# A change to a kernel

A Trainium2 kernel in Tile. Each change is traced through the code before it is run; then its result is given, and at the end why.

## The inputs

From the reference program:

~~~python
D_MODEL = 2048
BATCH = 1
SEQ = 512
DEPTH = 1
CHUNK = 64
D_RWKV = D_MODEL // 2
D_HGRN = D_MODEL - D_RWKV
RWKV_HEAD = 64
RWKV_HEADS = D_RWKV // RWKV_HEAD
DECAY_RANK = max(32, int(round(1.8 * D_RWKV ** 0.5 / 32)) * 32)
A_RANK = max(32, int(round(1.8 * D_RWKV ** 0.5 / 32)) * 32)
VRES_RANK = max(32, int(round(1.3 * D_RWKV ** 0.5 / 32)) * 32)
HGRN_EXPAND = 128
HGRN_HEADS = D_HGRN // HGRN_EXPAND
HGRN_HEAD_V = D_HGRN // HGRN_HEADS
RWKV_COLS = 4 * D_RWKV + DECAY_RANK + A_RANK
HGRN_COLS = 4 * D_HGRN
IN_COLS = RWKV_COLS + HGRN_COLS
ALPHA = (2 * DEPTH) ** 0.25
BETA = (8 * DEPTH) ** -0.25
LN_EPS = 1e-5
GN_EPS = 64e-5
RMS_EPS = 1e-5
LB_FLOOR = 1e-30
kernel_name = "rwkv7_hgrn2_parallel_deepnorm"
~~~

The reference program's inputs, by name, type and shape:

~~~text
x: float32 [1, 512, 2048]
w_in: float32 [1, 2048, 8320]
shift_mu: float32 [1, 4224]
w_decay0: float32 [1, 1024]
w_decay_up: float32 [1, 64, 1024]
a0: float32 [1, 1024]
a_up: float32 [1, 64, 1024]
k_k: float32 [1, 1024]
k_a: float32 [1, 1024]
r_k: float32 [1, 1024]
ln_x_w: float32 [1, 1024]
ln_x_b: float32 [1, 1024]
v_mix0: float32 [0, 1024]
v_mix_down: float32 [0, 1024, 32]
v_mix_up: float32 [0, 32, 1024]
lb_logits: float32 [1, 1024]
g_norm_w: float32 [1, 1024]
w_out: float32 [1, 2048, 2048]
ln_w: float32 [1, 2048]
ln_b: float32 [1, 2048]
~~~

## The kernel

This version passes the check below. Parts that the changes do not touch are left out, as marked.

~~~python
import math
import concourse.bass as bass
import concourse.tile as tile
from concourse import mybir
from concourse._compat import with_exitstack
F32 = mybir.dt.float32
F32R = mybir.dt.float32r
U8 = mybir.dt.uint8
AF = mybir.ActivationFunctionType
ALU = mybir.AluOpType
AX = mybir.AxisListType
PSUM = bass.MemoryType.PSUM
P = 128
T = 512
D = 2048
KT = D // P
DR = 1024
NPAIR = 8
NHEAD = 8
C = 64
NCH = T // C
LEVELS = (1, 2, 4, 8, 16)
MASKS = len(LEVELS) + 2
DECAY = math.exp(-0.5)
ALPHA = 2.0 ** 0.25
LN_EPS = 1e-5
GN_EPS = 64e-5
RMS_EPS = 1e-5
HALF = 1024
# ... lines 30 to 44 left out
def _last_quarters():
    o = [(2, 0)] + [(d, n + 3 - d) for n in range(13) for d in (2, 3)]
    return o + [(2, 14), (2, 15), (3, 13), (3, 14), (3, 15)]
SETS = {AF.Sigmoid: ("sigmoid",), AF.Tanh: ("exp", "sigmoid"), AF.Exp: ("exp",), AF.Ln: ("ln",)}
class Plan:
    AFTER = {"pe": 0.2, "act": 0.145, "dve": 0.13, "pool": 0.06, "dma": 0.0, None: 0.1}
    TO_PE = 0.12
    HOLD = {"whole": 0.6, "narrow": 0.6}
    TURN = 0.215
    REST = 1.5
    LEAD = -0.35
    SLACK = 0.6
    BURST, WITHIN = 68, 3.0
    EARLY = 0.5
    def __init__(self, room):
        self.clock = {"pe": 0.0, "dve": 0.0, "act": 0.0, "pool": 0.0, "sp": 0.0, "dma": 0.0}
        self.table = None
        self.mode, self.rest = ("main",), 0.0
        self.queues, self.waiting, self.hurry = [], {}, False
        self.ready, self.busy, self.banks = {}, {}, set()
        self.short = []
        self.room = room
        self.slots = {tag: [(0, 0.0)] * n for tag, n in room.items()}
        self.count, self.used = 0, {}
    def start(self, e, op):
        t = 0.0
        for r in op.reads:
            t = max(t, self.seen(r, e))
            if r in self.banks:
                t = max(t, self.done(r, e))
        for w in op.writes:
            t = max(t, self.done(w, e))
        return t
    def done(self, name, e):
        x, by = self.busy.get(name, (0.0, e))
        return (0.0 if e == "pe" else x) if by == e else x + self.AFTER[by]
    def seen(self, name, e):
        x, by = self.ready.get(name, (-1.0, None))
        if by == e == "pe":
            return x
        return x + self.AFTER[by] + (self.TO_PE if e == "pe" else 0.0)
    def turn(self, mode):
        return self.TURN if self.tiled(mode) != self.tiled(self.mode) else 0.0
    def tiled(self, mode):
        return mode if mode[0] == "narrow" else "whole"
    def best(self, op):
        c = []
        for e, cost, f in op.ways:
            if op.table and self.table not in op.table:
                cost += 1.3
            r = self.start(e, op)
            s = max(r, self.clock[e]) + (self.turn(op.mode) if e == "pe" else 0.0)
            c.append((s + cost, s, r, e, f))
        return min(c, key=lambda x: x[0])
    def issue(self, op, way=None):
        end, s, r, e, f = way or self.best(op)
        f()
        if e == "pe":
            self.mode = op.mode
            if op.mode[0] == "narrow":
                self.rest = end + self.REST
                self.short.append(end)
        if op.table and self.table not in op.table:
            self.table = op.table[0]
        self.clock[e] = end
        self.count += 1
        for x in op.reads + op.writes:
            self.used[x] = self.count
        for w in op.writes:
            self.ready[w] = (end, e)
            self.busy[w] = (end, e)
        for x in op.reads:
            if self.busy.get(x, (0.0, e))[0] <= end:
                self.busy[x] = (end, e)
    def room_for(self, n):
        since = self.clock["pe"] - self.WITHIN
        while self.short and self.short[0] < since:
            self.short.pop(0)
        return not self.short or len(self.short) + n <= self.BURST
    def fetched(self, tile, size):
        self.clock["dma"] = max(self.clock["dma"], self.clock["sp"]) + size * 128 / 360e3
        self.ready[tile.tensor.name] = (self.clock["dma"] + 1.8, "dma")
    def queue(self):
        self.queues.append([])
        return self.queues[-1]
    def add(self, queue, gen):
        queue.append([gen, None, False, 0])
    def free(self, tag, n=1):
        return len(self.slots[tag]) >= n
    def step(self, th):
        now = self.clock["pe"]
        gen, item, held = th[:3]
        if not held:
            item = next(gen, StopIteration)
            if item is StopIteration:
                th[0] = None
                return True
            th[1:3] = item, True
        if callable(item):
            if not item():
                return False
            th[3] = getattr(item, "batch", th[3])
        else:
            way = self.best(item)
            end, s, r, e, f = way
            if e == "pe":
                if th[3] and item.mode[0] == "narrow":
                    if not self.room_for(th[3]):
                        return False
                if r > now + self.LEAD or not self.worth(item, now):
                    return False
            elif s > now + self.SLACK or r > max(self.clock[e], now) + self.EARLY:
                return False
            self.issue(item, way)
            if item.mode[0] == "narrow":
                th[3] = 0
        th[2] = False
        return True
    def worth(self, op, now):
        if op.mode[0] == "narrow" and self.mode[0] != "narrow" and now < self.rest:
            return False
        if self.hurry or self.mode[0] != "main" or op.mode[0] == "main":
            return True
        self.waiting.setdefault(id(op), (now, op))
        kept = [t for t, o in self.waiting.values() if o.mode[0] == op.mode[0]]
        if len(kept) == 1 and now < kept[0] + self.HOLD[op.mode[0]]:
            return False
        self.waiting.clear()
        return True
    def pump(self):
        moved, again = False, True
        while again:
            again = False
            for q in self.queues:
                while q and self.step(q[0]):
                    moved = True
                    again = self.mode[0] != "main"
                    if q[0][0] is None:
                        q.pop(0)
        return moved
    def until(self, test):
        idle = 0
        while not test():
            if self.pump():
                idle = 0
            else:
                self.clock["pe"] += 0.05
                idle += 1
                if idle > 4000:
                    raise RuntimeError("no thread can go on")
    def run(self, gen):
        for item in gen:
            if callable(item):
                self.until(item)
            else:
                self.issue(item)
class Op:
    def __init__(self, ways, reads, writes, table=None, mode=("whole",)):
        def key(ap):
            return getattr(ap, "tensor", ap).name
        self.ways, self.table, self.mode = ways, table, mode
        self.reads, self.writes = [key(a) for a in reads], [key(a) for a in writes]
@with_exitstack
def mixer_kernel(ctx, tc, head, x_r, w_all, par, up, ln_wb, consts, hmask, out):
    nc = tc.nc
    pe, sc_e, dve, pool = nc.tensor, nc.scalar, nc.vector, nc.gpsimd
    cpool = ctx.enter_context(tc.tile_pool(name="cpool", bufs=1))
    spool = ctx.enter_context(tc.tile_pool(name="spool", bufs=1))
    ppool = ctx.enter_context(tc.tile_pool(name="ppool", bufs=1, space=PSUM))
    dpool = ctx.enter_context(tc.tile_pool(name="dpool", bufs=1, space=bass.MemoryType.DRAM))
    ctx.enter_context(tc.manual_schedule())
    uid = [0]
    def nm(s):
        uid[0] += 1
        return f"{s}{uid[0]}"
    PBUFS = {"main": 4, "mix": 4}
    BUFS = {"t": 18, "q4": 6, "big": 1, "inv": 2, "ia": 1, "g": 4, "wr": 2, "wh": 3, "wl": 3, "pf": 1,
            "pc": 4, "up": 1, "uph": 1, "mv": 4, "rs": 8, "zz": 2, "bd": 4, "sm": 2, "ksq": 3, "tot": 4, "nr": 2}
    plan = Plan({**BUFS, **PBUFS})
    tags = {}
    def st(tag, shape, dt=F32):
        return spool.tile(shape, dt, tag=tag, name=nm(tag), bufs=BUFS[tag])
    def take(tag, shape=(P, T), dt=F32):
# ... lines 228 to 231 left out
        if tag in PBUFS:
            t = ppool.tile(list(shape), dt, tag=tag, name=nm(tag), bufs=PBUFS[tag])
            plan.banks.add(t.tensor.name)
        else:
            t = st(tag, list(shape), dt)
        name = t.tensor.name
        plan.busy[name] = (slot[1], None)
        tags[name] = tag
        return t
    def drop(*tiles):
        for t in tiles:
            name = t.tensor.name
            plan.slots[tags.pop(name)].append((plan.used.get(name, plan.count), plan.busy[name][0]))
    def room(**need):
        return lambda: all(plan.free(tag, n) for tag, n in need.items())
    def has(S, *names):
        return lambda: all(n in S for n in names)
    def landed(*tiles, n=0):
        names = [getattr(t, "tensor", t).name for t in tiles]
        def test():
            now = plan.clock["pe"] + plan.LEAD
            if not plan.free("mix") or min(plan.slots["mix"])[1] + 0.15 > now:
                return False
            return all(n in plan.ready and plan.seen(n, "pe") <= now for n in names)
        test.batch = n
        return test
    def send(o, i, cost=0.44):
        nc.sync.dma_start(o, i)
        plan.clock["sp"] = max(plan.clock["sp"], plan.clock["pe"]) + cost
    def size(ap):
        n = 1
        for s in ap.shape[1:]:
            n *= s
        return n
    def mm(o, l, r, start=True, stop=True, cost=None, **kw):
# ... lines 267 to 274 left out
        else:
            cost = n / 600 + 0.005
        return Op([("pe", cost, lambda: pe.matmul(o, l, r, start=start, stop=stop, **kw))], [l, r], [o],
                  mode=("narrow", l.shape[0], 32 if m <= 32 else 64 if m <= 64 else P) if narrow
                  else ("main",) if r.dtype == F32R else ("whole",))
    def tr(o, i):
        return Op([("pe", 0.11, lambda: pe.transpose(o, i, ident))], [i], [o])
    def moved(o, i):
        return 0.1 if o.shape[0] < P else 0.0
    def act_way(o, i, f, scale=1.0, bias=0.0):
        cost = 0.09 + size(o) * 0.00085 + moved(o, i) + (0.06 if isinstance(scale, bass.AP) else 0.0)
        if f == AF.Copy:
            return "act", cost, lambda: sc_e.activation(o, i, f, scale=scale)
        return "act", cost, lambda: sc_e.activation(o, i, f, scale=scale, bias=bias)
    def act(o, i, f, scale=1.0, bias=0.0):
        return Op([act_way(o, i, f, scale, bias)], [i], [o], SETS.get(f))
    def dve_op(reads, o, f, n=None, per=0.00104, base=0.07):
        return Op([("dve", base + (n or size(o)) * per, f)], reads, [o])
    def tt(o, a, b, f=ALU.mult, base=None):
        return dve_op([a, b], o, lambda: dve.tensor_tensor(o, a, b, f),
                      base=base or 0.16 if o.shape[0] < P and size(o) == C and o.tensor.name in tags else 0.07)
    def banked(ap):
        return 0.00104 if ap.tensor.name in plan.banks else 0.00076
    def ts(o, a, s1, s2, f1, f2=None):
        if f2 is None:
            return dve_op([a], o, lambda: dve.tensor_scalar(o, a, s1, None, f1), per=banked(a))
        return dve_op([a], o, lambda: dve.tensor_scalar(o, a, s1, s2, f1, f2), per=banked(a))
    def stt(o, a, s, b, f1, f2):
        return dve_op([a, b], o, lambda: dve.scalar_tensor_tensor(o, a, s, b, f1, f2), per=0.00113,
                      base=0.085 if o.shape[0] == P and size(o) > P else 0.12 if o.shape[0] == P
                      else 0.21 if size(o) == C else 0.165)
    def red(o, i):
        return dve_op([i], o, lambda: dve.tensor_reduce(o, i, AX.X, ALU.add), size(i))
    def cpred(o, m, i):
        return dve_op([i], o, lambda: dve.copy_predicated(o, m, i))
    def dtr(o, i):
        if i.shape[0] == P:
            return dve_op([i], o, lambda: dve.transpose(o, i), per=0.0011, base=0.05)
        return dve_op([i], o, lambda: dve.transpose(o, i), per=0.0019)
    def dve_tt_way(o, a, b, f=ALU.mult):
        return "dve", 0.08 + size(o) * 0.00105, lambda: dve.tensor_tensor(o, a, b, f)
    def pool_tt_way(o, a, b, f=ALU.mult):
        return "pool", 0.1 + size(o) * 0.0029, lambda: pool.tensor_tensor(o, a, b, f)
    def pool_tt(o, a, b, f):
        return Op([pool_tt_way(o, a, b, f)], [a, b], [o])
    def rsqrt(o, i):
        return Op([("pool", {1: 0.5, 4: 1.35, 8: 1.8}[size(o)],
                    lambda: pool.tensor_tensor(o, i, mhalf[:, : size(o)], ALU.pow))], [i], [o])
    def memset(o, v):
        return Op([("pool", 0.1 + size(o) * 0.00083, lambda: pool.memset(o, v))], [], [o])
    def copy(o, i, scale=1.0):
        if scale != 1.0:
            f = lambda: dve.tensor_scalar(o, i, scale, None, ALU.mult)
        else:
            f = lambda: dve.tensor_copy(o, i)
        return Op([act_way(o, i, AF.Copy, scale), ("dve", 0.07 + size(o) * banked(i) + moved(o, i), f)], [i], [o])
    def blocks(t, n):
        return t.rearrange("p (a c j) -> p a c j", a=4, c=n)
    def turned(dst, src, tmp, rows=4):
        far = dpool.tile([P, rows, size(tmp) // rows], F32, tag=nm("far"), name=nm("far"))
        yield dtr(tmp.rearrange("p b c j -> p c b j"), src)
        yield lambda: by_now(tmp)
        yield lambda: plan.clock["sp"] <= plan.clock["pe"] + 0.2
        send(far, tmp.rearrange("p b c j -> p b (c j)"))
        late = 4.2 + max(0, size(tmp) - T) * 0.002
        there = plan.busy[tmp.tensor.name] = (plan.clock["sp"] + late, "dma")
        for b in range(rows):
            yield lambda: there[0] <= plan.clock["pe"] and plan.clock["sp"] <= plan.clock["pe"] + 0.2
            send(dst(b).rearrange("i a c j -> i a (c j)"), far[:, b].rearrange("(a i) x -> i a x", a=4))
        plan.ready[dst(0).tensor.name] = (plan.clock["sp"] + late, "dma")
    splits = plan.queue()
    evacs = plan.queue()
    def split(hi, lo, raw):
        yield act(hi, raw, AF.Copy)
        yield tt(lo, raw, hi.bitcast(F32), ALU.subtract)
    def wide(tag):
        return spool.tile([P, T], F32R, tag=tag, name=nm(tag), bufs=KT)
    xh, xl = [wide("xh") for _ in range(KT)], [wide("xl") for _ in range(KT)]
    raws, parts = {}, {}
    FIRST = 3
    nhead = 2 * FIRST
    nload = w_all.shape[0] + nhead
    QT = HALF // 2
    def load(j):
        if j < nload:
            raws[j] = st("wr", [P, HALF])
            send(raws[j], w_all[j - nhead])
            plan.fetched(raws[j], 4 * HALF)
    last_parts = 2 * nload - 2 * KT
    whole_parts, over, ring = set(), {}, []
    def ready(i, home=None):
        if i < 2 * nload and i not in parts:
            parts[i] = home() if home else tuple(st(t, [P, QT], F32R) for t in ("wh", "wl"))
            if not home:
                ring.append(i)
                before = ring[-1 - BUFS["wh"]] if len(ring) > BUFS["wh"] else -1
                for t in parts[i]:
                    plan.busy[t.tensor.name] = (over.get(before, 0.0), "pe")
            def run():
                yield from split(*parts[i], raws[i // 2][:, i % 2 * QT : i % 2 * QT + QT])
                whole_parts.add(i)
                if i % 2:
                    load(i // 2 + 2)
            plan.add(splits, run())
    def three(ps, lh, ll, rh, rl, first, last):
        n = size(rh)
        for i, (l, r) in enumerate(((lh, rh), (lh, rl), (ll, rh))):
            plan.clock["pe"] += n / 2400 + 0.0145 + plan.turn(("main",))
            plan.mode = ("main",)
            pe.matmul(ps, l, r, start=first and i == 0, stop=last and i == 2)
            plan.pump()
        if last:
            plan.ready[ps.tensor.name] = plan.busy[ps.tensor.name] = (plan.clock["pe"], "pe")
    def by_now(t):
        n = t.tensor.name
        return n in plan.ready and plan.seen(n, "pe") <= plan.clock["pe"] + plan.LEAD
    def part(i, width):
        ready(i)
        for k in range(len(over), min(i, last_parts)):
            over[k] = plan.clock["pe"]
        hi, lo = parts[i]
        plan.until(lambda: i in whole_parts and by_now(lo))
        return (hi.rearrange("p (k c) -> p k c", c=width), lo.rearrange("p (k c) -> p k c", c=width))
    def main_ps(tags=("main",)):
        def test():
            now = plan.clock["pe"]
            free = [t for t in tags if plan.free(t) and min(plan.slots[t])[1] + 0.15 <= now]
            if not free and plan.free("mix", 3) and sorted(plan.slots["mix"])[0][1] + 0.15 <= now:
                free = ["mix"]
            return free
        plan.until(test)
        return take(min(test(), key=lambda t: min(plan.slots[t])[1]))
# ... lines 407 to 420 left out
    def rows(q, width, lh, ll, fin, order=range(KT), hook=None, tags=("main",)):
        pss = []
        per = QT // width
        for j in range(KT // per):
# ... lines 425 to 427 left out
            for t in range(4):
                if j == 0:
                    pss.append(main_ps(tags)[:, :width])
                if 0 < t < 3:
                    ready(q + j + t)
                sl = slice(t * P, t * P + P)
                for kk in range(per):
                    n = j * per + kk
# ... lines 436 to 440 left out
    def unit(n=1):
        u = nunit[0]
        nunit[0] += n
        return u
    cst = cpool.tile([P, 3 * P + 32], F32, tag="cst", name="cst")
# ... lines 446 to 449 left out
    reset = cpool.tile([P, T], mybir.dt.bfloat16, tag="reset", name="reset")
    ones_r = cpool.tile([P, P], F32R, tag="ones_r", name="ones_r")
    hm = cpool.tile([P, 16 * MASKS], U8, tag="hm", name="hm")
    pr = cpool.tile([P, NPC], F32, tag="pr", name="pr")
    om = cpool.tile([P, 33], F32, tag="om", name="om")
    half = cpool.tile([P, 8, 8], F32, tag="half", name="half")
    mhalf = cpool.tile([P, 8], F32, tag="mhalf", name="mhalf")
    lw = cpool.tile([P, 6, 8], F32, tag="lw", name="lw")
    olb, lbm = lw[:, 4], lw[:, 5]
    HW0, HA0, HKA, HRK, HGW, HGB, HHW, HOKA = range(8)
    def hcol(i, p):
        return half[:, i, p : p + 1]
    def pcol(base, p):
        return pr[:, base + p : base + p + 1]
    def constants():
        raw = st("ksq", [P, T])[:, : 16 * MASKS]
        for t, a in ((pr, par), (cst, consts), (raw, hmask)):
            send(t, a)
            plan.fetched(t, 4 * size(t))
        yield ts(om, pr[:, PC_MU : PC_MU + 33], -1.0, 1.0, ALU.mult, ALU.add)
# ... lines 470 to 474 left out
        yield memset(reset[:, ::C], 0.0)
        yield dve_op([raw], hm, lambda: dve.tensor_copy(hm, raw))
        for q in range(4):
            yield act(ones_r[32 * q : 32 * q + 32], ones_blk[64 * (q % 2) : 64 * (q % 2) + 32], AF.Copy)
    def lower_bounds():
        l = pr[:, PC_LB : PC_LB + 8]
        yield tt(lw[:, 0], l, l, ALU.max)
        yield tt(lw[:, 1], l, lw[:, 0], ALU.subtract)
        yield act(lw[:, 1], lw[:, 1], AF.Exp)
        yield dve_op([lw], lw, lambda: dve.reciprocal(lw[:, 2], lw[:, 1]), 8)
        yield tt(lw[:, 2], lw[:, 2], lw[:, 1])
        yield tt(lw[:, 3], lw[:, 2], lw[:, 2], ALU.subtract)
        yield ts(lw[:, 4], lw[:, 3], -1.0, 1.0, ALU.mult, ALU.add)
        yield ts(lw[:, 5], lw[:, 3], 1e-30, None, ALU.max)
    def chunks(t):
        return t.rearrange("p (c s) -> p c s", s=C)
    asking = [NPAIR + NHEAD // 2]
    def evac_room(n=1):
        return lambda: plan.free("t", n + (4 if asking[0] else 0))
    def shift(ps, col, put):
        def run():
            yield evac_room()
            t = take("t")
            yield act(t, ps, AF.Identity, scale=om[:, col : col + 1])
            yield stt(t[:, 1:], ps[:, : T - 1], pcol(PC_MU, col), t[:, 1:], ALU.mult, ALU.add)
            drop(ps)
            put(t)
        plan.add(evacs, run())
    gated = [None] * KT
    SPILL = (0, 1, 2, 3, 4, 5, 8, 9, 10, 11, 12, 13)
    spill = dpool.tile([len(SPILL), P, T], F32, tag="spill", name="spill")
    def put_gated(k, g):
        gated[k] = g
        if k in SPILL:
            def run():
                yield lambda: by_now(g)
                send(spill[SPILL.index(k)], g)
                drop(g)
            plan.add(stores, run())
    scores = {}
    ups = []
    def next_up():
        if len(ups) < NPAIR:
            upw = take("up", [P, 2, P])
            send(upw, up[len(ups)])
            plan.fetched(upw, 8 * P)
            ups.append(upw)
    hc = [slice(64 * h, 64 * h + 64) for h in range(2)]
    hb = [slice(2 * h, 2 * h + 2) for h in range(2)]
    def halves(t):
        return t.rearrange("p (c a j) -> p c a j", a=2, j=32)
    def paired(f, g):
        for i, t in enumerate((f, g)):
            for h in range(2):
                yield t[32 * h : 32 * h + 32], slice(64 * h + 32 * i, 64 * h + 32 * i + 32)
    def head_sums(f, g, hl):
        own = slice(0, 64)
        yield tt(f[own], f[own], g[own], ALU.add)
        yield act(hl[own], f[own], AF.Copy)
        yield tt(hl[64:128], f[own], hl[own].bitcast(F32), ALU.subtract, 0.15)
    def rwkv_prep(S, p):
# ... lines 536 to 538 left out
        yield room(t=3, q4=2, uph=1, pf=1)
# ... lines 540 to 543 left out
        uph = take("uph", [P, 2, P], F32R)
        yield act(uph, upw, AF.Copy)
        for i, own in enumerate((slice(64, 128), slice(0, 64))):
            yield tt(uph[own, i], upw[own, i], uph[own, i].bitcast(F32), ALU.subtract)
        drop(upw)
        yield has(W, "wa")
        for i, (o, xs, low, h) in enumerate(((sg, wah, wlo, HW0), (a, aah, alo, HA0))):
# ... lines 551 to 555 left out
            yield mm(ps, uph[:, i], low, start=False)
            yield act(o, ps, AF.Tanh, scale=0.5, bias=hcol(h, p))
            drop(ps)
        drop(uph)
        yield Op([act_way(sg, sg, AF.Identity, bias=1.0),
                  ("dve", 0.08 + T * 0.0008, lambda: dve.tensor_scalar(sg, sg, 1.0, None, ALU.add))], [sg], [sg])
        yield Op([("dve", 1.15, lambda: dve.tensor_tensor_scan(sg, reset, sg, 0.0, ALU.mult, ALU.add))],
                 [reset, sg], [sg])
        pf = take("pf", [P, NCH, C + 1])
        yield memset(pf[:, :, 0:1], 1.0)
        yield has(S, "k")
        k = S["k"]
        yield act(kx2, k, AF.Identity, scale=pcol(PC_KK, p))
        yield room(ksq=2)
        sq, hl = take("ksq"), take("ksq", [P, T], F32R)
        sp = pf[:, :, 1:]
        for o, rows_ in paired(sp, chunks(sq)):
            x = chunks(kx2)[rows_]
            yield Op([act_way(o, x, AF.Square), dve_tt_way(o, x, x)], [x], [o])
        yield from head_sums(sp, chunks(sq), chunks(hl))
        drop(sq)
# ... lines 577 to 580 left out
        yield room(ksq=1)
# ... lines 582 to 584 left out
        yield act(rn, rn, AF.Ln)
        yield act(rn, rn, AF.Exp, scale=-0.5)
        yield act(pf[:, :, 1:], chunks(sg), AF.Exp, scale=-DECAY / 2)
        yield act(sg, sg, AF.Exp, scale=DECAY / 2)
        pinv = sg
        S["pc"] = pc = take("pc", [P, NCH])
# ... lines 591 to 594 left out
        yield tt(ar[:, :, :C], chunks(kap), pf[:, :, :C])
        yield stt(kap, a, 1.0, kap, ALU.add, ALU.mult)
        yield stt(bk[:, :, :C], chunks(kap), 0.5, chunks(pinv), ALU.mult, ALU.mult)
        yield ts(a, a, hcol(HKA, p), hcol(HOKA, p), ALU.mult, ALU.add)
        yield tt(k, k, a)
# ... lines 600 to 607 left out
        drop(pf)
        yield stt(r, r, hcol(HRK, p), k, ALU.mult, ALU.mult)
        drop(k)
        S["ar"] = ar
# ... lines 612 to 616 left out
        yield landed(bk, ar, n=16)
# ... lines 618 to 629 left out
    def rwkv_turn(S, bk, r):
        yield room(q4=1)
        tmp = take("q4", [P, NCH, P])
        bk4 = blocks(bk.rearrange("p c f -> p (c f)"), NCH)
        yield from turned(lambda b: bk4[32 * b : 32 * b + 32], bk, blocks(tmp.rearrange("p c f -> p (c f)"), NCH))
        yield act(tmp.rearrange("p c (a j) -> p c a j", j=32), bk4.rearrange("p a c j -> p c a j"), AF.Copy)
        drop(bk)
        S["bk"] = tmp
        yield has(S, "v")
        yield room(ksq=2)
# ... lines 640 to 652 left out
        yield room(zz=1)
        z = take("zz", [P, 4, NCH, 32])
        yield room(ksq=1)
# ... lines 656 to 659 left out
    def folded(SS, sc, far, keep):
# ... lines 661 to 663 left out
        for half, (z, bk) in enumerate(zip(zs, bks)):
# ... lines 665 to 667 left out
            for c in range(NCH // 2):
                for c in (c, c + NCH // 2):
                    i, cs = half * 16 + 2 * c, slice(c * C, c * C + C)
                    up = c >= NCH // 2
                    for h in range(2):
# ... lines 673 to 679 left out
            for h in range(2):
                yield copy(bk[0:64, :, hc[h]], chunks(pb[hc[h]]))
                yield copy(z[0:64, hb[h]].rearrange("p a c j -> p c a j"), halves(pv[hc[h]]), scale=-1.0)
            drop(pv, pb)
            for h in range(2):
                for i, pr_ in enumerate(prs):
                    cs = slice(4 * i, 4 * i + 4)
                    yield copy(sc[0:64, 1, half * 16 + 8 * i + h : half * 16 + 8 * i + 8 : 2], chunks(pr_[hc[h]])[:, cs])
            drop(*prs)
        drop(*keep)
    def outputs(SS, sc):
        yield room(mix=2)
# ... lines 692 to 705 left out
    def rwkv_invert(SS, sc_all, far, keep):
        yield room(inv=2)
# ... lines 708 to 711 left out
        a_i = a_i.rearrange("p (t s) -> p t s", s=32)
        upper = [slice(16 * half + 8, 16 * half + 16) for half in range(2)]
        for half, u in enumerate(upper):
            yield copy(far[1][64:128, 8 * half : 8 * half + 8], sc_all[0:64, 1, u])
        for q in range(2):
            qs = slice(32 * q, 32 * q + 32)
            yield dtr(a_i[qs], sc[qs, :, qs].rearrange("p i t -> p t i"))
        yield memset(a_i.rearrange("p t s -> p (t s)")[:, ::33], 1.0)
# ... lines 720 to 730 left out
        def quarters(prod, *needs):
            yield landed(*needs, n=32)
            pt = take("mix")
            pq = pt.rearrange("p (i f) -> p i f", f=32)
            for j in range(8):
                for g in range(4):
                    yield mm(pq[32 * g : 32 * g + 32, j], *prod(8 * g + j))
            return pt, [pq[32 * g : 32 * g + 32, :8] for g in range(4)]
# ... lines 739 to 749 left out
    def rwkv_scan(SS, sc):
        pcs, ars, bks, zzs, os = ([S[n] for S in SS] for n in ("pc", "ar", "bk", "zz", "o"))
        yield room(bd=4)
        bdss = [[take("bd", [P, P]) for _ in range(2)] for _ in SS]
        def block(ps, h):
            return ps[hc[h], h * 64 : h * 64 + 64]
# ... lines 756 to 760 left out
        for c in range(NCH):
# ... lines 762 to 765 left out
            if c > 0:
# ... lines 767 to 773 left out
                if more:
                    for new, old, pc in zip(news, olds, pcs):
                        yield act(new, old, AF.Copy, scale=pc[:, c : c + 1])
                for px, o in zip(pxs, os):
                    yield copy(o[64 * (c % 2) : 64 * (c % 2) + 64, c // 2], px[64:128, :P])
                    drop(px)
            if more:
# ... lines 781 to 785 left out
                for pd, new, pc in zip(pds, news, pcs):
                    for h in range(2):
                        yield stt(new[hc[h], hc[h]], block(pd, h), pc[hc[h], c : c + 1],
                                  new[hc[h], hc[h]], ALU.mult, ALU.add)
                    drop(pd)
                olds = news
        drop(*ars, *bks, *pcs, *bdss[0], *bdss[1])
    def rwkv_finish(S, p):
        o_all = S["o"]
        yield room(sm=1, ksq=1)
# ... lines 796 to 807 left out
        yield room(ksq=1)
# ... lines 809 to 813 left out
        yield room(g=1, ksq=1)
        g = take("g")
        sz = take("ksq")
        z = S["z"]
        yield act(sz, z, AF.Tanh, scale=0.5)
        c4, b4 = (t.rearrange("p (c a j) -> p c a j", a=4, j=32) for t in (g, S["bv"]))
        for a in range(4):
            yield stt(c4[:, :, a], o4[:, a], hcol(HGW, p), b4[:, :, a], ALU.mult, ALU.add)
        yield stt(z, sz, 1.0, z, ALU.add, ALU.mult)
        yield stt(g, g, hcol(HGB, p), z, ALU.add, ALU.mult)
        drop(z, S["bv"], S["ot"], sz)
        put_gated(p, g)
# ... lines 826 to 831 left out
        def run():
            yield from rwkv_scan(SS, sc)
            yield from outputs(SS, sc)
            drop(sc)
            for i, S in enumerate(SS):
                plan.add(finishes[i], rwkv_finish(S, 2 * grp + i))
        plan.add(scans[0], run())
    def tiles(t):
        return t.rearrange("p (c t) -> p c t", t=P)
    def hgrn_heads(SS, h0):
        yield lambda: all(has(S, "f", "q")() for S in SS)
        yield room(q4=2, tot=4, nr=2)
# ... lines 844 to 851 left out
        def blocks32(ps, n, k, moving):
            for b in range(16):
                c, g = b // 4, slice(b % 4 * 32, b % 4 * 32 + 32)
                yield mm(ps[g, c * n : c * n + n], k[:, b * 32 : b * 32 + 32], moving(b))
        def merge(near, m, w, scores):
            yield cpred(near.rearrange("p c (b two w) -> p c b two w", two=2, w=w)[:, :, :, 1],
                        hm[:, m * 16 : m * 16 + 16].rearrange("p (b w) -> p b w", w=w)[
                            :, None].to_broadcast([P, 4, 16 // w, w]),
                        scores.rearrange("p c (b w) -> p c b w", w=w))
# ... lines 861 to 871 left out
        def second(a, w):
            return a.rearrange("p (a b two w) -> p a b two w", a=16, two=2, w=w)[:, :, :, 1]
        def columns_of(x, i, w):
            return x[:, :, 16 * i : 16 * i + 16].rearrange("p a (b w) -> p a b w", w=w)
        def grow(k, t0, hw):
            kv = k.rearrange("p (b two w) -> p b two w", two=2, w=hw)
            tv = t0[:, : T // hw].rearrange("p (b two) -> p b two", two=2)
            return tt(kv[:, :, 0], kv[:, :, 0], tv[:, :, 1:2].to_broadcast([P, T // (2 * hw), hw]))
        for m, w in enumerate((2, 4, 8, 16, 32, 64, 128)):
# ... lines 881 to 920 left out
            if w < 64:
# ... lines 922 to 924 left out
                for i, (pi, near) in enumerate(zip(pss, nears)):
# ... lines 926 to 928 left out
                    if w == 16:
                        for g in range(4):
                            gs = slice(g * 32, g * 32 + 32)
                            yield copy(dgs[i][gs, :, gs], near[gs])
            else:
                both = ((hw, kept, kept), (w, ks, qs))
                for v, (w1, k1, q1) in enumerate(both):
                    n = P // (2 * w1)
                    for i, (q, k) in enumerate(zip(q1, k1)):
                        pi = ps[:, P * (2 * v + i) : P * (2 * v + i) + P]
                        for b in range(4 * n):
                            o = b * 2 * w1
                            g, at = (b % 2 * 64, b // 2 * 64) if w1 == 64 else (b % 4 * 32, b // 4 * 32)
                            yield mm(pi[g : g + w1, at : at + w1], k[:, o : o + w1], q[:, o + w1 : o + 2 * w1])
                for v, (w1, k1, q1) in enumerate(both):
                    for i, dg in enumerate(dgs):
                        pi = ps[:, P * (2 * v + i) : P * (2 * v + i) + P]
# ... lines 946 to 962 left out
    def hgrn_out(S, h, q, k, dt_, dg, tot, tots):
        yield room(g=1)
        g = take("g")
        kt = state = tiles(k)[:, 0:3]
        if h < 6:
# ... lines 968 to 971 left out
            drop(tmp)
            yield act(kt.rearrange("p c (a j) -> p c a j", j=32), g4.rearrange("p a c j -> p c a j"), AF.Copy)
        else:
            yield landed(k)
# ... lines 976 to 980 left out
        yield has(S, "i")
        yield room(rs=1)
        i_all = S["i"]
        hs = slice(h % 4 * P, h % 4 * P + P)
        yield landed(i_all, k)
        ps = take("mix")
# ... lines 987 to 989 left out
        for t in (1, 2):
            yield stt(state[:, t], state[:, t - 1], tot[:, t : t + 1], ps[:, t * P : t * P + P], ALU.mult, ALU.add)
        drop(ps, *tots)
        yield landed(dg, k, q)
# ... lines 994 to 1000 left out
        yield act(o2, po, AF.Square)
        rs = take("rs", [P, 8])[:, :4]
        yield red(rs, tiles(o2))
        yield ts(rs, rs, 1.0 / P, 4.0 * RMS_EPS, ALU.mult, ALU.add)
        yield rsqrt(rs, rs)
        yield tt(tiles(o2), tiles(po), rs[:, :, None].to_broadcast([P, 4, P]))
        drop(po, k, dt_, rs)
        S["used"]()
        if h < 6:
# ... lines 1010 to 1016 left out
            for a in range(4):
                yield stt(c4[:, :, a], o4[:, a], hcol(HHW, h), s4[:, :, a], ALU.mult, ALU.mult)
            drop(S["g"], o2)
        else:
# ... lines 1021 to 1024 left out
            yield has(S, "g")
            yield stt(g, pn, hcol(HHW, h), S["g"], ALU.mult, ALU.mult)
            drop(S["g"], pn, o2)
        put_gated(8 + h, g)
    def silu2(ps, put):
        def run():
            yield evac_room()
            t = take("t")
            yield act(t, ps, AF.Tanh, scale=0.5)
            yield stt(t, t, 1.0, ps, ALU.add, ALU.mult)
            drop(ps)
            put(t)
        plan.add(evacs, run())
    def gates(ps, h, put):
        def run():
            yield evac_room(2)
            f, k = take("t"), take("t")
            yield act(f, ps, AF.Sigmoid)
            yield act(k, ps, AF.Sigmoid, scale=-1.0)
            drop(ps)
            yield ts(f, f, olb[:, h : h + 1], lbm[:, h : h + 1], ALU.mult, ALU.add)
            yield ts(k, k, olb[:, h : h + 1], None, ALU.mult)
            put(f, k)
        plan.add(evacs, run())
# ... lines 1049 to 1054 left out
    WARM, T0 = 9, 4.2
    dve.memset(zero, 0.0)
    for _ in range(WARM):
        pe.matmul(warm, zero, zero)
    plan.busy[warm.tensor.name] = (T0, "pe")
    drop(zero, warm)
    firsts, arrived = {}, {}
    def fetch(k):
        raw = firsts[k] = take("q4", [P, T + FIRST * P])
        if k == 1:
            nc.scalar.dma_start(raw, head[k])
        elif k:
            send(raw, head[k])
        else:
            nc.scalar.dma_start(raw[:, T:], head[k, :, T:])
            for c in (slice(0, T // 2), slice(T // 2, T)):
                send(raw[:, c], head[k, :, c])
        plan.fetched(raw, 4 * size(raw))
    def arrive(k):
        raw = firsts[k]
        yield room(t=2)
        hi, lo = (take("t", [P, FIRST * P], F32R) for _ in range(2))
        if k == 1:
            yield act(xh[k], raw[:, :T], AF.Copy)
            yield dve_op([raw], hi, lambda: dve.tensor_copy(hi, raw[:, T:]))
            yield tt(xl[k], raw[:, :T], xh[k].bitcast(F32), ALU.subtract)
            yield tt(lo, raw[:, T:], hi.bitcast(F32), ALU.subtract)
# ... lines 1082 to 1084 left out
        else:
            yield act(hi, raw[:, T:], AF.Copy)
            c0, c1 = slice(0, T // 2), slice(T // 2, T)
            yield act(xh[k][:, c0], raw[:, c0], AF.Copy)
            yield dve_op([raw], xh[k], lambda: dve.tensor_copy(xh[k][:, c1], raw[:, c1]), T // 2)
            yield tt(lo, raw[:, T:], hi.bitcast(F32), ALU.subtract)
            yield tt(xl[k], raw[:, :T], xh[k].bitcast(F32), ALU.subtract)
# ... lines 1092 to 1098 left out
    def product(k, low, of, a):
        ops = arrived[k][low][:, a * P : a * P + P], (xh, xl)[of][k]
        plan.until(lambda: by_now(arrived[k][low]) and by_now(ops[1]))
        plan.clock["pe"] += T / 2400 + 0.0145
        pe.matmul(pss[a], *ops, start=k == 0 and low == of == 0, stop=k == KT - 1 and low == 1)
        plan.busy[arrived[k][low].tensor.name] = (plan.clock["pe"], "pe")
        plan.pump()
    queued = 0
# ... lines 1107 to 1124 left out
    for ps in pss:
        plan.ready[ps.tensor.name] = plan.busy[ps.tensor.name] = (plan.clock["pe"], "pe")
    ps0 = pss[0]
    wah, aah, wlo, alo = (cpool.tile([P, T], F32R, tag=n, name=n) for n in ("wah", "aah", "wlo", "alo"))
    W = {}
    def put_wa(t):
        def run():
            f = take("t")
            lo, hi = slice(0, 64), slice(64, 128)
            yield act(f[lo], t[lo], AF.Tanh)
            yield act(f[hi], t[lo], AF.Tanh)
            yield act(wah, f, AF.Copy)
            yield memset(wlo[hi].bitcast(F32), 0.0)
            yield memset(alo[lo].bitcast(F32), 0.0)
            yield tt(wlo[lo], f[lo], wah[lo].bitcast(F32), ALU.subtract)
            yield copy(t[lo], t[hi])
            yield act(aah, t, AF.Copy)
            yield tt(alo[hi], t[hi], aah[hi].bitcast(F32), ALU.subtract)
            drop(t, f)
# ... lines 1144 to 1150 left out
    def reload(n):
        while len(asked) < min(n, KT):
            k = korder[len(asked)]
            asked.append(k)
            if k in SPILL:
                plan.until(lambda: gated[k] is not None and (plan.free("t") or plan.free("g")))
                gated[k] = take("t" if plan.free("t") else "g")
                send(gated[k], spill[SPILL.index(k)])
                plan.fetched(gated[k], 4 * T)
    def split_gated(n):
        while len(whole) < min(n, KT):
            k = korder[len(whole)]
            reload(len(whole) + 5)
            plan.until(lambda: gated[k] is not None)
            gh[k], gl[k] = wide("xh"), wide("xl")
            plan.run(split(gh[k], gl[k], gated[k]))
            drop(gated[k])
            whole.append(k)
    def begin_out(j):
        reload(4)
        if j:
            split_gated(j)
    col0 = {"r": 0, "k": 8, "v": 16, "z": 24}
    SS = [{} for p in range(NPAIR)]
    HURRY = _order()[-6:]
    HS = [{} for _ in range(NHEAD)]
    for name, j in _order()[1:]:
        if name == "i":
            ia = []
            def used(ia=ia):
                ia.append(None)
                if len(ia) == 5:
                    drop(ia[0])
            def fin(t, ps, ia=ia, j=j, used=used):
                def run():
                    if t == 0:
                        yield room(ia=1)
                        ia.append(take("ia", [P, 4, T]))
                    yield copy(ia[0][:, t], ps)
                    drop(ps)
                    if t == 3:
                        for S in HS[4 * j : 4 * j + 4]:
                            S.update(i=ia[0], used=used)
                plan.add(evacs, run())
            rows(4 * unit(4), T, xh, xl, fin)
            continue
        plan.hurry = (name, j) in HURRY
        if name == "k":
            plan.add(preps, rwkv_prep(SS[j], j))
            if j % 2 == 1:
                plan.add(groups, rwkv_group(SS[j - 1 : j + 1], j // 2))
        if name == "q":
            if j % 2 == 0:
                plan.add(heads, hgrn_heads(HS[j : j + 2], j))
        if name == "k":
            SS[j]["begun"] = True
        if (name, j) in (("k", 0), ("r", 0)):
            ps = pss["wkr".index(name)]
        else:
            ps = proj(unit(), begin_out if (name, j) == ("z", NPAIR - 1) else None)
        if name in col0:
            shift(ps, col0[name] + j, lambda t, S=SS[j], n=name: S.__setitem__(n, t))
        elif name == "f":
            gates(ps, j, lambda f, k, S=HS[j]: S.update(f=f, k=k))
        else:
            silu2(ps, lambda t, S=HS[j], n=name: S.__setitem__(n, t))
    sums, norms = plan.queue(), plan.queue()
    stats = cpool.tile([P, 4, 5, 6], F32, tag="stats", name="stats")
    ys = [[None] * 4 for _ in range(4)]
    yt = []
    lnw = []
    def keyed(op, reads, writes):
        op.reads, op.writes = reads, writes
        return op
    def y_keys(t, c0, c1):
        return [f"y{t}_{c}" for c in range(c0 // 64, c1 // 64)]
    def premultiply(t, d):
        if t == 3:
            k = y_keys(t, d * T, d * T + T)
            yield keyed(tt(ys[t][d], ys[t][d], lnw[0][:, 0, d * T : d * T + T]), k, k)
    def columns(t, d):
        c0, c1 = d * T, d * T + T
        return (ys[t][d], lnw[0][:, 0, c0:c1], lnw[0][:, 1, c0:c1], out[t * P : t * P + P, c0:c1],
                y_keys(t, c0, c1))
    def small(op, reads, writes):
        op.ways = [("dve", 0.07, op.ways[0][2])]
        return keyed(op, reads, writes)
    def norm_keys(t):
        return [[f"{n}{t}"] for n in ("stat", "mean", "var", "neg", "rstd", "bias")]
    def spread(t, mv, rs, n):
        k_st, k_mv, k_v, k_n, k_r, k_m = norm_keys(t)
        yield keyed(Op([("dve", 0.29, lambda: dve.bn_aggr(mv[:, 0:2], stats[:, t, :n]))], [], []), k_st, k_mv + k_v)
        yield small(ts(mv[:, 1:2], mv[:, 1:2], LN_EPS, None, ALU.add), k_v, k_v)
        yield keyed(rsqrt(rs, mv[:, 1:2]), k_v, k_r)
    def finish(t):
        mv, rs = take("mv", [P, 4]), take("rs", [P, 1])
        k_st, k_mv, k_v, k_n, k_r, k_m = norm_keys(t)
        yield from spread(t, mv, rs, 4)
        def norm():
            ahead = []
            for d in range(5):
                if d < 4:
                    y, w, b, o, k = columns(t, d)
                    yield lambda: f"scaled{t}_{d}" in done
                    yield keyed(tt(y, y, w), k, k)
                    ahead.append((y, b, o, k))
                if d:
                    y, b, o, k = ahead.pop(0)
                    yield keyed(tt(y, y, b, ALU.add), k, k)
                    send(o, y)
        plan.add(norms, norm())
        yield small(stt(mv[:, 3:4], mv[:, 0:1], -1.0, rs, ALU.mult, ALU.mult), k_mv + k_r, k_m)
        for d in range(4):
            y, w, b, o, k = columns(t, d)
            yield keyed(Op([("act", 0.6, lambda y=y: sc_e.activation(
                y, y, AF.Identity, scale=rs, bias=mv[:, 3:4]))], [], []), k + k_r + k_m, k)
            done.add(f"scaled{t}_{d}")
    def finish_last(t, pbs, weigh):
        mv, rs = take("mv", [P, 4]), take("rs", [P, 1])
        k_st, k_mv, k_v, k_n, k_r, k_m = norm_keys(t)
        dg = st("ksq", [P, T])[:, :P]
        yield from spread(t, mv, rs, 5)
        def made():
            for d in (2, 3):
                yield mm(pbs[d], dg, columns(t, d)[1], start=False)
                done.add(f"made{d}")
        def less_mean(d):
            y, w, b, o, k = columns(t, d)
            return keyed(stt(y, w, mv[:, 2:3], y, ALU.mult, ALU.add), k + k_n, k)
        def norm():
            yield small(ts(mv[:, 2:3], mv[:, 0:1], -1.0, None, ALU.mult), k_mv, k_n)
            yield less_mean(0)
            yield from weigh()
            yield small(stt(mv[:, 3:4], mv[:, 0:1], -1.0, rs, ALU.mult, ALU.mult), k_mv + k_r, k_m)
            yield keyed(Op([("act", 0.25, lambda: sc_e.activation(dg, ident, AF.Copy, scale=mv[:, 3:4]))], [], []),
                        k_m, [dg.tensor.name])
            plan.add(scans[0], made())
            yield less_mean(1)
            for d in range(4):
                y, w, b, o, k = columns(t, d)
                if d >= 2:
                    yield lambda: f"made{d}" in done
                for c in (slice(0, T),) if d < 3 else (slice(0, T // 2), slice(T // 2, T)):
                    if d < 2:
                        yield keyed(stt(y, y, rs, b, ALU.mult, ALU.add), k + k_r, k)
                    else:
                        p = pbs[d]
                        kc = y_keys(t, d * T + c.start, d * T + c.stop)
                        yield keyed(stt(y[:, c], y[:, c], rs, p[:, c], ALU.mult, ALU.add),
                                    kc + k_r + [p.tensor.name], kc)
                    send(o[:, c], y[:, c])
        plan.add(norms, norm())
    done = set()
    def row_out(t, d, ps):
        y = ys[t][d] = yt[4 * t + d]
        xr = xrs[t]
        k = y_keys(t, d * T, d * T + T)
        def run():
            yield keyed(stt(y, xr, ALPHA, ps, ALU.mult, ALU.add), [xr.tensor.name, ps.tensor.name], k + [y.tensor.name])
            drop(ps, xr)
            plan.add(sums, rest())
        def rest():
            yield keyed(Op([("dve", 0.07 + T * 0.00105, lambda: dve.bn_stats(stats[:, t, d], y))], [], []),
                        k, [f"stat{t}"])
            if d == 3:
                yield from finish(t)
            else:
                yield from premultiply(t, d)
        plan.add(evacs, run())
    xrs = {}
    def residual(t, d):
        plan.until(room(g=1))
        xrs[t] = take("g")
        send(xrs[t], x_r[t, :, d * T : d * T + T])
        plan.fetched(xrs[t], 4 * T)
    def fin(t, ps, d):
        if d == 0 and t == 0:
            for i in range(8):
                y2 = take("q4" if i < 6 else "inv", [P, 2, T])
                yt.extend((y2[:, 0], y2[:, 1]))
        row_out(t, d, ps)
    def ahead(j, d):
        if d == 0:
            split_gated(j + 2)
            if j == 8:
                plan.until(room(big=1))
                lnw.append(take("big", [P, 2, D]))
                send(lnw[0], ln_wb[None].to_broadcast([P, 2, D]))
                plan.fetched(lnw[0], 8 * D)
        if 0 <= j - KT // 2 - 3 < 4:
            residual(j - KT // 2 - 3, d)
    banks = ("main", "mix")
    for d in range(2):
        rows(4 * unit(4), T, gh, gl, lambda t, ps, d=d: fin(t, ps, d), korder, lambda j, d=d: ahead(j, d),
             banks if d else banks[:1])
    q0 = 4 * unit(8)
    seq = _last_quarters()
    homes = {}
    def home(n):
        if n < 9:
            return lambda: tuple(take("t", (P, QT), F32R) for _ in range(2))
        if n == 9:
            def one():
                z = take("zz", (P, 2, QT), F32R)
                return z[:, 0], z[:, 1]
            return one
        if n == 10:
            return lambda: tuple(take("ksq", (P, QT), F32R) for _ in range(2))
        if n < 13:
            def both():
                if not homes:
                    homes["ia"] = take("ia", (P, 4, QT), F32R)
                return homes["ia"][:, 2 * (n - 11)], homes["ia"][:, 2 * (n - 11) + 1]
            return both
    def quarters(upto):
        for i in range(min(upto, len(seq))):
            d, n = seq[i]
            ready(q0 + i, home(n) if d == 3 else None)
    pss = []
    for j in range(KT):
        ahead(j, 2)
        hi, lo = part(q0 + seq.index((2, j)), T)
        for t in range(4):
            if j == 0:
                pss.append(main_ps(banks))
            if 0 < t < 3:
                quarters(seq.index((2, j + t)) + 1 if j + t < KT else seq.index((3, j + t - 3)) + 1)
            sl = slice(t * P, t * P + P)
            three(pss[t], gh[korder[j]][:, sl], gl[korder[j]][:, sl], hi, lo, j == 0, j == KT - 1)
            if j == KT - 1:
                fin(t, pss[t], 2)
    LATE = KT - 4
    def row_last(t, d, ps, halves):
        y = ys[t][d] = yt[4 * t + d]
        xr = xrs[t]
        k = y_keys(t, d * T, d * T + T)
        def run():
            yield keyed(stt(y, xr, ALPHA, ps, ALU.mult, ALU.add), [xr.tensor.name, ps.tensor.name], k + [y.tensor.name])
            drop(ps, xr)
            for i in range(2):
                yield lambda: len(halves) > i
                c = slice(i * T // 2, i * T // 2 + T // 2)
                kc = y_keys(t, d * T + c.start, d * T + c.stop)
                yc, pc = y[:, c], halves[i]
                def weigh():
                    w = lnw[0][:, 0, d * T + c.start : d * T + c.stop]
                    yield keyed(tt(yc, yc, w), kc, kc)
                yield keyed(tt(yc, yc, pc, ALU.add), kc + [pc.tensor.name], kc)
                yield keyed(Op([("dve", 0.07 + T // 2 * 0.00105,
                                 lambda: dve.bn_stats(stats[:, t, d + i], yc))], [], []), kc, [f"stat{t}"])
                if i == 1:
                    yield room(mix=2)
                    pbs = {e: take("mix") for e in (2, 3)}
                    plan.add(scans[1], biased(pbs))
                    yield from finish_last(t, pbs, weigh)
                    return
                yield from weigh()
        def biased(pbs):
            for e in (2, 3):
                yield mm(pbs[e], ident, columns(t, e)[2], stop=False)
        plan.add(sums, run())
    for t in range(4):
        sl = slice(t * P, t * P + P)
        ps = main_ps(banks if t == 3 else banks)
        for n, k in enumerate(korder[:LATE] if t == 3 else korder):
            if t == 0 and n == 1:
                quarters(len(seq))
            if n == 4:
                residual(t, 3)
            hi, lo = part(q0 + seq.index((3, n)), T)
            three(ps, gh[k][:, sl], gl[k][:, sl], hi, lo, n == 0, n == KT - 1 or t == 3 and n == LATE - 1)
        if t < 3:
            row_out(t, 3, ps)
            continue
        halves = []
        row_last(t, 3, ps, halves)
        for i in range(2):
            c = slice(i * T // 2, i * T // 2 + T // 2)
            ph = main_ps(banks)[:, : T // 2]
            for n in range(LATE, KT):
# ... lines 1431 to 1444 left out
    def cols(m, c0, n, per):
        a = m[:, c0 : c0 + n].reshape(KT // per, per, P, n).transpose(0, 2, 1, 3)
        units.append(a.reshape(KT // per, P, per * n))
# ... lines 1448 to 1461 left out
    def ch(a):
        return a.reshape(-1, P).T
# ... lines 1464 to 1488 left out
def kernel(**inputs):
# ... lines 1490 to 1494 left out
    args = [
        nc.dram_tensor(n, a.shape, mybir.dt.from_np(a.dtype), kind="ExternalInput").ap()
        for n, a in arrays.items()
    ]
    out = nc.dram_tensor("out", (T, D), F32, kind="ExternalOutput").ap()
# ... lines 1500 to 1504 left out
~~~

## The check

Each version is built for the chip and then run in the instruction-level simulator with its race detector on. The run must end, and the outputs must be finite and agree with the reference within bounds. A version can fail by a data race, a semaphore race, a deadlock, NaN or inf, wrong values, a read of memory that it has not written, or a refusal by the build. The simulator fills memory that was never written with NaN and refuses most reads of bytes that still belong to an earlier tile. Tile gives a tile its slot at its first write; tiles of one tag take their slots in the order in which the code first writes them, while other ready work may be reordered; a deadlock over slots is found when the kernel is built.

## Change 1, to the kernel above

~~~diff
--- before.py
+++ after.py
@@ -1277,28 +1277,38 @@
         def less_mean(d):
             y, w, b, o, k = columns(t, d)
             return keyed(stt(y, w, mv[:, 2:3], y, ALU.mult, ALU.add), k + k_n, k)
+        def scaled(d, c):
+            y, w, b, o, k = columns(t, d)
+            kc = y_keys(t, d * T + c.start, d * T + c.stop)
+            add = b if d < 2 else pbs[d]
+            return keyed(stt(y[:, c], y[:, c], rs, add[:, c], ALU.mult, ALU.add),
+                         kc + k_r + ([pbs[d].tensor.name] if d >= 2 else []), kc)
+        def store(eng, d, c):
+            y, w, b, o, k = columns(t, d)
+            eng.dma_start(o[:, c], y[:, c])
         def norm():
+            both, left, right = slice(0, T), slice(0, T // 2), slice(T // 2, T)
             yield small(ts(mv[:, 2:3], mv[:, 0:1], -1.0, None, ALU.mult), k_mv, k_n)
             yield less_mean(0)
-            yield from weigh()
             yield small(stt(mv[:, 3:4], mv[:, 0:1], -1.0, rs, ALU.mult, ALU.mult), k_mv + k_r, k_m)
             yield keyed(Op([("act", 0.25, lambda: sc_e.activation(dg, ident, AF.Copy, scale=mv[:, 3:4]))], [], []),
                         k_m, [dg.tensor.name])
             plan.add(scans[0], made())
+            y, w, b, o, k = columns(t, 0)
+            yield keyed(Op([("act", 0.6, lambda: sc_e.activation(y, y, AF.Copy, scale=rs))], [], []), k + k_r, k)
+            yield keyed(pool_tt(y, y, b, ALU.add), k, k)
+            store(nc.scalar, 0, both)
+            yield from weigh()
             yield less_mean(1)
-            for d in range(4):
-                y, w, b, o, k = columns(t, d)
-                if d >= 2:
-                    yield lambda: f"made{d}" in done
-                for c in (slice(0, T),) if d < 3 else (slice(0, T // 2), slice(T // 2, T)):
-                    if d < 2:
-                        yield keyed(stt(y, y, rs, b, ALU.mult, ALU.add), k + k_r, k)
-                    else:
-                        p = pbs[d]
-                        kc = y_keys(t, d * T + c.start, d * T + c.stop)
-                        yield keyed(stt(y[:, c], y[:, c], rs, p[:, c], ALU.mult, ALU.add),
-                                    kc + k_r + [p.tensor.name], kc)
-                    send(o[:, c], y[:, c])
+            yield scaled(1, both)
+            store(nc.sync, 1, both)
+            yield lambda: "made2" in done
+            yield scaled(2, both)
+            store(nc.sync, 2, both)
+            yield lambda: "made3" in done
+            for c in (left, right):
+                yield scaled(3, c)
+                store(nc.sync, 3, c)
         plan.add(norms, norm())
     done = set()
     def row_out(t, d, ps):
~~~

### Trace

1. The diff, hunk by hunk.
- One hunk, inside `finish_last` (called with t=3). It adds `scaled(d, c)`, which builds the final `stt` on column block d, slice c.
- It adds `store(eng, d, c)`, a bare `eng.dma_start(o[:, c], y[:, c])` with no update of `plan.clock["sp"]`.
- In `norm()`, `yield from weigh()` moves from after `less_mean(0)` to after block 0's store.
- Block 0's final `stt` becomes an ACT Copy with `scale=rs` plus a Pool add of `b`; its store goes to `nc.scalar`.
- Blocks 1, 2 and 3 are unrolled, with stores on `nc.sync`. No pool tag, tile or PSUM bank is added.

2. Arithmetic of block 0. Row block t=3 has `premultiply` for d<3, so y already holds y·w. `less_mean(0)` gives w·(-mean)+y, with `mv[:, 2:3]` written by the preceding `small(ts(...))`. The old finish was `stt(y, y, rs, b, mult, add)` = y·rs+b. The new one is Copy(rs·y), then `pool_tt(y, y, b, ALU.add)`: the same value. The Trainium skill's ScalarE page gives `out = func(scale * in + bias)` with FP32 compute, so the rounding change is at fp32 level. It closes.

3. Arithmetic of the rest. d=1: `less_mean(1)`, then `scaled(1, both)`, where `add = b if d < 2`. d=2 and d=3: `add = pbs[d]`, which holds b from `biased` plus w·(-mean·rs) from `made` through the diagonal `dg`. The result is y·w·rs + b - mean·rs·w. The slices cover 0:512, 0:512 and, for d=3, 0:256 and 256:512. All four blocks of 512 columns are written once. It closes.

4. Does moving `weigh` leave any block 3 data unweighted? The left half is weighed in `run` at i=0 by `yield from weigh()`. At i=1 the closure's `c`, `yc` and `kc` are those of the right half, and `run` returns after `finish_last`, so they never change again. `norm` yields it before `less_mean(1)`, hence before `scaled(3, left)` and `scaled(3, right)`. Nothing between its old and new place reads y(3): `small`, `dg`, the Copy and the Pool add touch mv, dg and y(0). `bn_stats` for that half was issued before `finish_last`. Closed by the order of yields in one generator.

5. Late binding. The Copy lambda captures `y` of `norm`. That local is assigned once, by `y, w, b, o, k = columns(t, 0)`; `scaled`, `store` and `less_mean` have their own locals. The old loop reassigned y; the new body does not. The lambda runs in `issue` before the generator resumes in any case. `pool_tt` is called with its four arguments, and its `keyed` lists replace the tensor names. It closes.

6. Is a store traced before its producer? `step` takes an item by `next(gen)`, keeps it held until `self.issue(item, way)` calls f(), and only then resumes. So `store(nc.scalar, 0, both)` is executed after the Pool add was emitted, and each `nc.sync` store after its `stt`. Trace order is therefore Copy, add, DMA, and Tile generates the semaphores from the RAW and WAW on y: DVE `less_mean(0)` to ACT, ACT to Pool, Pool to the DMA. The planner keys only steer order; they do not replace those waits.

7. Operand legality. y is a half of a `[P, 2, T]` tile of tag `inv` (t=3, d=0 is yt[12], i=6), so it is in SBUF. b is `lnw[0][:, 1, 0:512]`, from tag `big` in SBUF. GpSimd therefore touches no PSUM. Both operands are F32 and [128, 512]. Each Q7 core handles its own 16 partitions, and the add's y comes from ACT through a wait, so stale reads across Pool cores do not arise. Copy with a pointer scale is the form `act(new, old, AF.Copy, scale=pc[:, c : c + 1])`; rs is [P,1], written by Pool `rsqrt` in `spread`, and it served as `scale=rs` in `finish`. The new slices `add[:, c]` on a [P, T] bank or AP are plain. It closes.

8. Can ACT hang on its own queue? After the Copy, ACT's next item here is the DMA, which waits for Pool. Pool waits for the earlier Copy. ACT's `dg` activation precedes both, so `made` does not depend on the DMA. Any later ACT work stalls behind it but does not feed the add, since the add's waits for its operands point back in trace order. The waits are acyclic.

9. Does `made` now overtake `biased`? `made` is added earlier by one `weigh`, about 0.34 in planner time. `biased` was added to `scans[1]` before `finish_last`. Its operands ident and lnw are old; what gates it is the slot time of `pbs`. `made` is gated by the same banks, and also by `dg`, which follows bn_aggr 0.29, the Pool rsqrt 0.5, several 0.07 steps and 0.25 on ACT. The `start=True` matmul on each bank is thus issued well before. The planner's end loop is in lines left out, and the forecast does not lean on it.

10. PSUM. `scaled(2, both)` is traced only after `"made2" in done`, which is set on resumption after the matmul was issued; `made3` likewise guards block 3. `scaled` lists `pbs[d].tensor.name` among its reads. DVE reading pbs[2] beside PE writing pbs[3] concerns two separate `mix` tiles, hence two banks. The DVE page's rule about different start quadrants does not apply, since all operands start at partition 0. It closes.

11. Two HWDGE queues store to `out`. Completion across queues is unordered, but destinations are disjoint: rows 384:512, columns 0:512 on ACT against 512:2048 on SP. Sources: yt[12] and yt[13] share one tile, and the DVE writes to [:, 1] do not overlap the DMA's read of [:, 0]. No later write to y(0) exists, and the y tiles are never dropped after this. Skipping the `plan.clock["sp"]` update changes only timing estimates. It closes.

12. Weighing. No fault was met. The riskiest new access is the ACT-queue store of block 0 after a Pool write. It is closed by `store` running only after `issue` has emitted `pool_tt`, with Tile's wait on y. The second riskiest is the later `weigh`, closed by its place before `scaled(3, left)`. The forecast is a pass.

Verdict before the run: it passes the check (chance of passing: 95 in 100).

### Result

The version passed the check.

## Why change 1 passed

A near version was refused by the build:

~~~text
ValueError: I-10370: Engine Pool is invalid for TensorScalarPtr instruction. Must be DVE. A scalar_tensor_tensor runs only on the Vector engine (DVE), and the compiler refuses the program. Use nc.vector.scalar_tensor_tensor
  line 179, in pump: while q and self.step(q[0]):
  line 158, in step: self.issue(item, way)
  line 101, in issue: f()
  line 1284, in <lambda>: return keyed(Op([("pool", 0.1 + (c.stop - c.start) * 0.0029, lambda: pool.scalar_tensor_tensor(
~~~

From that version to this one:

~~~diff
--- before.py
+++ after.py
@@ -1278,10 +1278,7 @@
             y, w, b, o, k = columns(t, d)
             return keyed(stt(y, w, mv[:, 2:3], y, ALU.mult, ALU.add), k + k_n, k)
-        def scaled(way, d, c):
+        def scaled(d, c):
             y, w, b, o, k = columns(t, d)
             kc = y_keys(t, d * T + c.start, d * T + c.stop)
-            if way == "pool":
-                return keyed(Op([("pool", 0.1 + (c.stop - c.start) * 0.0029, lambda: pool.scalar_tensor_tensor(
-                    y[:, c], y[:, c], rs, b[:, c], ALU.mult, ALU.add))], [], []), kc + k_r, kc)
             add = b if d < 2 else pbs[d]
             return keyed(stt(y[:, c], y[:, c], rs, add[:, c], ALU.mult, ALU.add),
@@ -1298,18 +1295,18 @@
                         k_m, [dg.tensor.name])
             plan.add(scans[0], made())
-            yield scaled("pool", 0, both)
+            y, w, b, o, k = columns(t, 0)
+            yield keyed(Op([("act", 0.6, lambda: sc_e.activation(y, y, AF.Copy, scale=rs))], [], []), k + k_r, k)
+            yield keyed(pool_tt(y, y, b, ALU.add), k, k)
             store(nc.scalar, 0, both)
             yield from weigh()
             yield less_mean(1)
-            yield scaled("dve", 1, left)
-            store(nc.sync, 1, left)
-            yield scaled("pool", 1, right)
-            store(nc.scalar, 1, right)
+            yield scaled(1, both)
+            store(nc.sync, 1, both)
             yield lambda: "made2" in done
-            yield scaled("dve", 2, both)
+            yield scaled(2, both)
             store(nc.sync, 2, both)
             yield lambda: "made3" in done
             for c in (left, right):
-                yield scaled("dve", 3, c)
+                yield scaled(3, c)
                 store(nc.sync, 3, c)
         plan.add(norms, norm())
~~~

The easiest place to break was the instruction that finishes block 0 off the Vector engine. The near version built it as `pool.scalar_tensor_tensor(`, reached from `yield scaled("pool", 0, both)` and `yield scaled("pool", 1, right)`. The message refuses it: "Engine Pool is invalid for TensorScalarPtr instruction. Must be DVE." That rule decides the near version, and it comes from the message.

The passing version deletes the `if way == "pool":` branch. It splits block 0 into two instructions: `sc_e.activation(y, y, AF.Copy, scale=rs)` on ACT, then `pool_tt(y, y, b, ALU.add)`, which is `pool.tensor_tensor`. The Trainium skill's GPSIMD page describes a TENSOR_TENSOR add on that engine. The kernel itself already uses `pool.tensor_tensor` in `rsqrt`. Both inputs lie in SBUF: y in an `inv` tile and b in `lnw[0]`, so Pool meets no PSUM. Every `scalar_tensor_tensor` that remains in this `norm` goes through `stt`, which calls `dve.scalar_tensor_tensor`.

Values hold: `less_mean(0)` comes first, and rs·y followed by adding b equals the old fused form up to fp32 rounding. `store(nc.scalar, 0, both)` runs only after `issue` has emitted the add, so Tile can order the DMA behind it. `weigh` still precedes `scaled(3, c)`.

The trace in hindsight. The forecast was right. Step 7 comes nearest to deciding it: it places y and b in SBUF and checks shapes and dtype. It tests operands, yet does not ask whether Pool accepts the instruction kind, which is what separated the near version. Steps 4 and 6 close the moved `weigh` and the new store.



Step 9 rests on planner estimates: its "issued well before" for the `start=True` matmuls is not fixed by any dependency in `made`, and it admits that part of the final loop is left out. The passing run settles that doubt for this schedule. The run also settles, in the simulator, the two-queue stores and ACT waiting on Pool. Chip behaviour is not run.

To carry over. When a change moves a step from the Vector engine to Pool, check that Pool accepts that instruction kind as well as its operands: here `tensor_tensor` passed and `scalar_tensor_tensor` was refused.
